# A change to a kernel

A Trainium2 kernel in raw Bass for eight cores. Each change is traced through the code before it is run; then its result is given, and at the end why.

## The inputs

From the reference program:

~~~python
D_MODEL = 1024
BATCH = 16
SEQ = 256
DEPTH = 4
DEC_BATCH = 8
DEC_SEQ = 1024
PAST_LEN = 256
GRID_W = 64
A_W = D_MODEL // 2
NA_HEADS = 8
NA_DH = (D_MODEL // 2) // NA_HEADS
NA_W = NA_HEADS * NA_DH
KH_MAX = 8
KW = 16
QB = 16
KB = QB + KW
POOL_W = D_MODEL // 2
POOL_WINDOWS = (2, 4, 8, 16)
N_POOL_GROUPS = 4
POOL_G = POOL_W // N_POOL_GROUPS
MLA_HEADS = 8
NOPE = 64
ROPE = 32
QK_DIM = NOPE + ROPE
V_DIM = 64
Q_LORA = 384
KV_LORA = 256
ROPE_BASE = 10000.0
MLP_HIDDEN = 4 * D_MODEL
N_EVEN = (DEPTH + 1) // 2
N_ODD = DEPTH // 2
Q_BLOCK = 128
DENSE_KEY_LIMIT = 1024
NEG_INF = -1e30
EPS = 1e-6
kernel_name = "hybrid_dit_prefix_ctx_step"
def setup_inputs(seed: int = 0) -> dict:
    key = jax.random.key(seed)
    ks = jax.random.split(key, 32)
    f32 = jnp.float32
    def nrm(k, shape, scale=1.0):
        return jax.random.normal(k, shape, f32) * scale
    def gain(k, shape):
        return 1.0 + 0.1 * jax.random.normal(k, shape, f32)
    D = D_MODEL
    even_in = 3 * A_W + 3 * NA_W
    odd_in = POOL_W + Q_LORA + KV_LORA + ROPE
    return {
        "x_prompt": nrm(ks[0], (BATCH, SEQ, D)),
        "x_sample": nrm(ks[1], (DEC_BATCH, DEC_SEQ, D)),
        "cache_na_k": nrm(ks[2], (DEC_BATCH, N_EVEN, PAST_LEN, NA_HEADS, NA_DH)),
        "cache_na_v": nrm(ks[3], (DEC_BATCH, N_EVEN, PAST_LEN, NA_HEADS, NA_DH)),
        "cache_mla_ckv": nrm(ks[4], (DEC_BATCH, N_ODD, PAST_LEN, KV_LORA)),
        "cache_mla_kpe": nrm(ks[5], (DEC_BATCH, N_ODD, PAST_LEN, ROPE)),
        "c": nrm(ks[6], (DEC_BATCH, D)),
        "c_ctx": nrm(ks[7], (D,)),
        "ada_w": nrm(ks[8], (DEPTH, D, 6 * D), 0.5 * D ** -0.5),
        "ada_b": nrm(ks[9], (DEPTH, 6 * D), 0.02),
        "norm1_g": gain(ks[10], (DEPTH, D)),
        "norm2_g": gain(ks[11], (DEPTH, D)),
        "mlp_w1": nrm(ks[12], (DEPTH, D, MLP_HIDDEN), D ** -0.5),
        "mlp_w2": nrm(ks[13], (DEPTH, MLP_HIDDEN, D), MLP_HIDDEN ** -0.5),
        "even_w_in": nrm(ks[14], (N_EVEN, D, even_in), D ** -0.5),
        "even_conv_w": nrm(ks[15], (N_EVEN, 3, A_W), 3 ** -0.5),
        "na_q_norm": gain(ks[16], (N_EVEN, NA_DH)),
        "na_k_norm": gain(ks[17], (N_EVEN, NA_DH)),
        "na_rpb": nrm(ks[18], (N_EVEN, NA_HEADS, 2 * KH_MAX - 1, 2 * KW - 1), 0.1),
        "even_w_out": nrm(ks[19], (N_EVEN, A_W + NA_W, D), (A_W + NA_W) ** -0.5),
        "odd_w_in": nrm(ks[20], (N_ODD, D, odd_in), D ** -0.5),
        "pool_w": nrm(ks[21], (N_ODD, N_POOL_GROUPS, POOL_G, POOL_G), POOL_G ** -0.5),
        "pool_scale": gain(ks[22], (N_ODD, POOL_W)),
        "q_a_norm": gain(ks[23], (N_ODD, Q_LORA)),
        "w_q_b": nrm(ks[24], (N_ODD, Q_LORA, MLA_HEADS * QK_DIM), Q_LORA ** -0.5),
        "kv_a_norm": gain(ks[25], (N_ODD, KV_LORA)),
        "w_kv_b": nrm(ks[26], (N_ODD, KV_LORA, MLA_HEADS * (NOPE + V_DIM)), KV_LORA ** -0.5),
        "mla_q_norm": gain(ks[27], (N_ODD, QK_DIM)),
        "mla_k_norm": gain(ks[28], (N_ODD, QK_DIM)),
        "odd_w_out": nrm(ks[29], (N_ODD, POOL_W + MLA_HEADS * V_DIM, D), (POOL_W + MLA_HEADS * V_DIM) ** -0.5),
    }
~~~

## The kernel

This version passes the check below. Parts that the changes do not touch are left out, as marked.

~~~python
from contextlib import ExitStack
import numpy as np
import concourse.bass as bass
import concourse.mybir as mybir
from concourse.bass_utils import run_bass_kernel_spmd
F32 = mybir.dt.float32
BF16 = mybir.dt.bfloat16
AF = mybir.ActivationFunctionType
ALU = mybir.AluOpType
AXX = mybir.AxisListType.X
NCORES = 8
D = 1024
# ... lines 13 to 15 left out
COST = dict(pe=0.0, act=0.62, dve=0.72, pool=1.1, sp=0.1)
class Book:
# ... lines 18 to 25 left out
    def done(self, name, *signal):
        self.total[name] = self.total.get(name, 0) + 1
        self.at[signal] = (name, self.total[name])
        self.by[signal] = self.step
        self.cost[self.step] = self.cost.get(self.step, 0.0) + COST[self.step[0]]
        return self.handle(name), 1
    def columns(self, n):
        self.cost[self.step] = self.cost.get(self.step, 0.0) + max(n / 2400.0 + 0.0025, 0.03)
    def landed(self, name, *signal, mb=1.0):
        self.total[name] = self.total.get(name, 0) + 16
        self.at[signal] = (name, self.total[name])
        self.by[signal] = self.step
        self.cost[self.step] = self.cost.get(self.step, 0.0) + (0.55 if self.step[0] == "pool" else 0.1)
        self.load[signal] = mb
        return self.handle(name), 16
    def after(self, engine, *signals):
        need = {}
        for s in signals:
            if s is None or self.counted is None:
                continue
            self.needs.setdefault(self.step, set()).add(s)
            name, v = self.counted[s]
            if v > self.seen.get((engine, name), 0):
                self.seen[engine, name] = need[name] = v
        return [(self.handle(name), v) for name, v in need.items()]
# ... lines 51 to 54 left out
    def take(self, what, *freed):
        slot = min(range(self.n), key=lambda k: self.until[k])
        self.i += 1
        before, self.freed[slot] = self.freed[slot], freed
        self.until[slot] = max([self.over.get(x, 0.0) for x in freed if x] + [0.001 * self.i])
        self.place[what] = slot
        return slot, before
    def of(self, what):
        return self.place[what] if what in self.place else self.placed.get(what, 0)
# ... lines 64 to 67 left out
        before, self.freed[b] = self.freed[b], freed
# ... lines 69 to 71 left out
    def take(self, zone, until, what, *freed):
        return self.hold(min(zone, key=lambda b: self.until[b]), until, what, *freed)
    def of(self, what):
        return self.place[what] if what in self.place else self.placed.get(what, 0)
# ... lines 76 to 94 left out
def later(book, due):
    due = {s: due.get(s, k) for s, k in book.planned.items()}
    for _ in range(60):
# ... lines 98 to 106 left out
def schedule(book, early):
# ... lines 108 to 110 left out
    over, start, clock, queue = {}, {}, dict(pe=0.0, act=0.0, dve=0.0, pool=0.0, sp=0.0), [0.0]
# ... lines 112 to 129 left out
    while any(heads.values()):
# ... lines 131 to 164 left out
GP = Group("P", [0], 4, [(0, 2), (2, 2)])
GS = Group("S", [1, 2], 8, [(0, 8)])
CPK = (("c", 16), ("adab", 192), ("n1g", 32), ("n2g", 32), ("convw", 24), ("gqna", 2), ("gkna", 2), ("pscale", 8),
       ("qag", 6), ("kvag", 4), ("gqn", 2), ("gkn", 2), ("gqr", 64), ("gkr", 64))
CPN = sum(n for _, n in CPK)
# ... lines 170 to 224 left out
def lay(T, span, steps):
    t0, t1 = span
    whole = sum(c for _, c in steps)
# ... lines 228 to 241 left out
def even_heads_S(l, cost_conv):
    steps = []
    for j in range(4):
        slots = [("cx" if n < 2 else "cb", j + 1, n, k) for n in range(3) for k in range(2)] if cost_conv and j < 3 else []
        for hf in range(2):
            for n, u in enumerate(UNITS[hf]):
                steps.append((("h", "S", l, j, hf, n), unit_cost(u)))
                if slots and n % 2 == 1:
                    kind, jj, w, k = slots.pop(0)
# ... lines 251 to 253 left out
def plan():
    T = {}
    st = []
    for G, w, k in ((GP, 0, 0), (GP, 1, 0), (GS, 0, 0), (GS, 1, 0), (GP, 2, 0), (GS, 0, 1), (GS, 1, 1), (GS, 2, 0)):
# ... lines 258 to 264 left out
        for G in (GP, GS):
            for k in range(G.nb):
                st += [(("cx", G.name, 0, j, k, w), MM) for w in range(2)]
        for G in (GP, GS):
# ... lines 269 to 282 left out
    for G, key in ((GP, "aP"), (GS, "aS")):
# ... lines 284 to 295 left out
    for l in (1, 3):
        for G, key in ((GP, "aP"), (GS, "aS")):
            n, S = G.name, G.name == "S"
            st = []
            def kvb(kb, nt):
                return [(("kn", n, l, kb, j), 1.2 if nt == 4 else 0.7) for j in range(4)] + \
# ... lines 302 to 319 left out
        for G, key in ((GP, "mP"), (GS, "mS")):
# ... lines 321 to 337 left out
        for G in (GP, GS):
# ... lines 339 to 370 left out
                        ("cx", g, l, j, nb - 1, 1))
                for jp in range(2):
                    add("WC", ("wb", own, l, jp), ("even_w_in", l // 2, 8 + jp * 3), T["cb", fi, l, 2 * jp, 0, 2],
                        T["cb", g, l, 2 * jp + 1, nb - 1, 2] + 2, ("cb", g, l, 2 * jp + 1, nb - 1, 2))
    free = {"WC": [0.0] * N_WC, "WB": [0.0] * N_WB, "WA": [0.0] * 8}
    held = {k: [None] * len(v) for k, v in free.items()}
    loads, slot = [], {}
    for t0, res, what, src, t1, freed, ncol in sorted(use, key=lambda u: u[0]):
        room = 6 if what[0] == "ada" and res == "WA" and what[2] >= 8 else len(free[res])
        s = min(range(room), key=lambda x: free[res][x])
        due = max(t0 - (30.0 if what[:2] == ("ada", 0) else LEAD), free[res][s] + 0.3)
        loads.append((due, res, s, what, src, held[res][s], ncol))
        slot[what] = (res, s)
        free[res][s], held[res][s] = max(t1, due), freed
    loads.sort(key=lambda x: x[0])
    return loads, slot
ROUNDS, EARLY = 3, 10.0
SZ, BZ, PZ, JZ = 19008, 13056, 4608, 14592
ARENA_W = SZ + PZ
WA_AT = (4096, 5120, 9984, 11008, 12032, 13056, 6144, 7168)
WB_AT = 8960
def build(depth=4):
    return built()[0]
def built(rounds=ROUNDS, early=EARLY):
    T = plan()
    counted, placed, base, due, over = None, None, {}, {}, {}
    for n in range(rounds + 1):
        for _ in range(12):
            nc, book, rings = program(T, counted, placed, due, over)
            places = {k: r.place for k, r in rings.items()}
            same = counted == book.at and placed == places
            counted, placed, was = book.at, places, due
            due = later(book, base)
            if same and was == due:
                break
        print("round", n, "passes", _ + 1, same)
        if n < rounds:
            base, over = schedule(book, early)
            due = base
            print("scheduled", max(base.values()))
    return nc, book, rings
def program(T, counted, placed, due, over):
    nc = bass.Bass("TRN2", target_bir_lowering=False)
    loads, slot = tiles(T)
    def din(name, shape):
        return nc.dram_tensor(name, list(shape), F32, kind="ExternalInput").ap()
    def dout(name, shape):
        return nc.dram_tensor(name, list(shape), F32, kind="ExternalOutput").ap()
    xin = din("xin", (128, 3, 4096))
    cpk = din("cpk", (128, CPN))
    src = dict(ada_w=din("ada_w", (4, 24, 128, 2048)), mlp_w1=din("mlp_w1", (4, 16, 128, 2048)),
               mlp_w2=din("mlp_w2", (4, 16, 128, 2048)), even_w_in=din("even_w_in", (2, 12, 128, 2048)),
               even_w_out=din("even_w_out", (2, 4, 128, 2048)), odd_w_in=din("odd_w_in", (2, 4, 128, 2048)),
               odd_w_in2=din("odd_w_in2", (2, 128, 1280)), odd_w_out=din("odd_w_out", (2, 4, 128, 2048)))
    rpbx = din("rpbx", (2, 16, 128, 480))
# ... lines 426 to 437 left out
    nak_out = dout("nak_out", (2, 512, 512))
    nav_out = dout("nav_out", (2, 512, 512))
    ckv_out = dout("ckv_out", (2, 256, 512))
    kpe_out = dout("kpe_out", (2, 512, 32))
    with ExitStack() as st:
        book = Book(nc, st, counted, due)
        done, landed, after = book.done, book.landed, book.after
        def sb(name, shape, dt=F32):
            return st.enter_context(nc.sbuf_tensor(name, list(shape), dt))
# ... lines 447 to 460 left out
        RS = sb("RS", (128, 2, 512))
        SQn = sb("SQn", (128, 2, 512), BF16)
        SQ = sb("SQ", (128, 2, 512), BF16)
        NT = sb("NT", (128, 2, 512))
        SM = sb("SM", (128, 4, 8))
        RT = sb("RT", (128, 512))
        RK = sb("RK", (128, 128))
        arena = sb("arena", (128, ARENA_W))
        rings = {}
        def ring(name, n):
            rings[name] = Ring(n, (placed or {}).get(name, {}), over)
            return rings[name]
        banks = rings["banks"] = Banks((placed or {}).get("banks", {}), over)
        rSQn, rSQ, rRN, rRS, rNT, rSM = ring("SQn", 2), ring("SQ", 2), ring("RN", 1), ring("RS", 2), ring("NT", 2), ring("SM", 4)
        def view(lo, shape, dt=F32):
# ... lines 476 to 486 left out
        def slots(lo, n, shape, dt=F32):
            w = 1
            for s in shape[1:]:
                w *= s
            w = w if dt == F32 else (w + 1) // 2
            return [view(lo + k * w, shape, dt) for k in range(n)]
        WSLOT = dict(WC=[WC[:, s, :].rearrange("p (k c) -> p k c", k=8) for s in range(N_WC)],
                     WA=[view(lo, (128, 8, 256), BF16) for lo in WA_AT],
                     WB=slots(WB_AT, N_WB, (128, 8, 256), BF16))
# ... lines 496 to 525 left out
        def mlp_mem(G, l):
            m = Mem()
            lo = 0 if G.name == "S" else SZ
            m.hid = slots(lo, 2, (128, 8, G.n), BF16)
            n = 3 if G.name == "S" else 2
            m.msk = slots(lo + 8 * G.n, n, (128, 512), BF16)
            m.rmsk = ring("msk%s%d" % (G.name, l), n)
            return m
        def values(m, V):
            m.V = V
            m.vpair = lambda vt: V[:, vt * 4:vt * 4 + 4, :].rearrange("p j (s e) -> p j s e", e=64)[:, :, 0:3:2, :]
            m.vo = lambda vt, h: V[:, vt * 4 + h // 2, (h % 2) * 64:(h % 2) * 64 + 128]
        def even_mem(G, l):
            m, n = Mem(), G.name
            S = n == "S"
            lo = 0 if S else SZ
            m.q, m.k, m.aT = slots(lo, 3, (128, 4, G.n), BF16)
            lo = 6 * G.n if S else (JZ if l == 0 else BZ)
            nv = G.nt + (2 if S else 0)
            values(m, view(lo, (128, nv * 4, 192), BF16))
            lo += nv * 384
            m.cg, m.ub = slots(lo, 2, (128, G.n))
            lo += 2 * G.n
            if S:
                m.kc = view(lo, (128, 4, 256), BF16)
# ... lines 551 to 556 stand in the diff
                m.tt, m.rtt = slots(lo + 960, 2, (128, 4, 960), BF16), ring("tt%d" % l, 2)
            m.att = m.q
            return m
        def odd_mem(G, l):
            m, n = Mem(), G.name
            S = n == "S"
            nk = (256 if S else 0) + G.n
            lo = 0 if S else SZ
            m.KT = view(lo, (96, 8, nk), BF16)
            m.QT = view(lo + 4 * nk, (96, 8, G.n), BF16)
            lo += 4 * nk + 4 * G.n
            if not S:
                m.wk = view(lo, (128, 2, 512), BF16)
                lo = BZ
            nv = nk // 128
            values(m, view(lo, (128, nv * 4, 192), BF16))
            lo += nv * 384
            z1 = lo
            if S:
                m.wk = view(lo, (128, 2, 512), BF16)
                lo += 512
            m.wq = view(lo, (128, 3, 768), BF16)
            m.wv = view(lo + 1152, (128, 2, 512), BF16)
            lo += 1664
            m.ck = view(lo, (128, 2, 512), BF16)
            m.ql = view(lo + 512, (128, 3, 512), BF16)
            m.qt, m.rqt = slots(lo + 1280, 2, (128, 8, 96), BF16), ring("qt%s%d" % (n, l), 2)
            m.kp, m.rkp = slots(lo + 2048, 2, (128, 192), BF16), ring("kp%s%d" % (n, l), 2)
            m.sqq, m.rsqq = slots(lo + 2240, 2, (128, 384), BF16), ring("sqq%s%d" % (n, l), 2)
# ... lines 586 to 597 left out
            m.Pr, m.rPr = slots(lo + 1536, k, (128, 1024 if S else 512), BF16), ring("Pr%s%d" % (n, l), k)
# ... lines 599 to 603 left out
        AM = {(G.name, l): (odd_mem if l % 2 else even_mem)(G, l) for G in (GP, GS) for l in range(DEPTH)}
# ... lines 605 to 611 left out
        tms = slots(0, 8, (128, 512))
# ... lines 613 to 642 left out
        def free_V(G, l):
            if l == 0:
                return [("ada", 0, 7)] if G is GS else []
            if G is GS:
                return [("mf", "S", l - 1, 1, 7), ("epv", l, 3, 1)]
            return [("osv", l - 1, 7, 9)]
        def free_conv(G, l):
            return free_V(G, l) if l or G is GP else [("ada", 0, 19)]
# ... lines 651 to 667 left out
        def tensor(pe):
# ... lines 669 to 733 left out
            def out_proj(G, l):
                g, m = G.name, AM[G.name, l]
                lo, hi = (m.pool, m.att) if l % 2 else (m.aT, m.att)
                for k in range(G.nb):
                    for n in range(8):
# ... lines 739 to 745 left out
                        wt, sl = tile("wo", g, l, n // 2), slice(k * 512, (k + 1) * 512)
                        for kc in range(8):
                            i = mm(bank(b), wt[:, kc, n % 2 * 128:n % 2 * 128 + 128], lo[:, kc, sl] if kc < 4 else hi[:, kc - 4, sl], kc == 0, kc == 7)
                        i.then_inc(*done("attention output in PSUM", *lab))
            def qk_groups(G, l):
                for which, k, j in qk_order(G, l):
# ... lines 752 to 760 left out
                    i.then_inc(*done("queries and keys in PSUM", *lab))
# ... lines 762 to 769 left out
            def v_groups(G, l):
                own = "PS" if l == 0 else G.name
                for vt in range(G.nt):
                    yield T["v", G.name, l, vt]
                    lab = ("v", G.name, l, vt)
                    b, before = banks.take(ATT, T["v", G.name, l, vt] + 3.2, lab, ("V",) + lab[1:], ("vo",) + lab[1:] if G.name == "P" else None)
# ... lines 776 to 782 left out
                    i.then_inc(*done("values in PSUM", *lab))
# ... lines 784 to 811 left out
            def even_P_scores(l):
                m = AM["P", l]
                for j in range(4):
                    for s in range(2):
                        yield T["h", "P", l, j, s]
                        lab = (l, j, s)
                        sc, before = pair_banks(j * 2 + s, T["h", "P", l, j, s] + 2.0, ("eps",) + lab, ("epx",) + lab)
                        for w in after("pe", *before, ("qkn", "P", l, 0, 0, j), ("qkc", l, j)):
# ... lines 820 to 824 left out
                        i.then_inc(*done("scores in PSUM", "eps", *lab))
            def even_P_sums(l):
                m = AM["P", l]
                for j in range(4):
                    for s in range(2):
# ... lines 830 to 837 left out
                        for a in range(2):
                            for c in range(2):
                                i = mm(bank(4 + a)[:, s * 256:(s + 1) * 256], m.vo(s * 2 + c, 2 * j + a),
# ... lines 841 to 864 left out
            def even_S_sums(l):
                m = AM["S", l]
                for j in range(4):
                    for hf in range(2):
                        for n, (kind, rg, b) in enumerate(UNITS[hf]):
# ... lines 870 to 880 left out
                            for a in range(2):
                                if kind == "c":
                                    i = mm(bank(4 + a), m.vo(vt, 2 * j + a), p[:, a * 512:(a + 1) * 512], n == 0, False, True)
                                else:
                                    c, r0, r1, u, i0 = rg
                                    av = bank(4 + a).rearrange("p (r x) -> p r x", x=64)
                                    i = mm(av[:, r0 - 8 * hf:r1 - 8 * hf, b * 24:b * 24 + 40], m.vo(vt, 2 * j + a),
                                           p[:, a * 512:a * 512 + (r1 - r0) * 40].rearrange("p (r x) -> p r x", x=40), False, n == 7, True)
                            i.then_inc(*done("attention sums in PSUM", "esv", *lab))
            def latents(G, l):
                g, S = G.name, G.name == "S"
                for k in range(G.nb):
                    hb = blk(G.tbs[k])
                    for kind, n in (("lk", 2), ("lq", 3)):
                        for c in range(n):
                            if kind == "lq" and c == 0:
# ... lines 897 to 906 left out
                                i.then_inc(*done("rotary keys in PSUM", *lab))
# ... lines 908 to 932 left out
            def key_groups(G, l):
                g, m = G.name, AM[G.name, l]
                for kb in ((0, 1, 2) if g == "S" else (0,)):
                    ncol = 256 if g == "S" and kb == 0 else 512
                    nt = ncol // 128
                    for j in range(4):
                        yield T["kn", g, l, kb, j]
                        lab = ("kn", g, l, kb, j)
                        b, before = banks.take(ATT, T["kn", g, l, kb, j] + 2.4, lab, ("knq",) + lab[1:], ("knK", g, l, kb, 2 * j), ("knK", g, l, kb, 2 * j + 1))
# ... lines 942 to 945 left out
                        i.then_inc(*done("keys in PSUM", *lab))
                    for t in range(nt):
# ... lines 948 to 954 left out
                        i.then_inc(*done("values in PSUM", *lab))
            def key_sums(G, l):
                g = G.name
                for kb in ((0, 1, 2) if g == "S" else (0,)):
                    nt = 2 if g == "S" and kb == 0 else 4
                    for j in range(4):
                        yield T["kn", g, l, kb, j] + LAG["ks"]
                        before = ()
                        if j == 0:
                            b, before = banks.take(ATT, T["kn", g, l, kb, 3] + LAG["kr"] + 0.6, ("kst", g, l, kb), ("rk", g, l, kb))
# ... lines 965 to 978 left out
                    i.then_inc(*done("turned keys in PSUM", "kT", g, l, kb))
# ... lines 980 to 1063 left out
            def odd_S_sums(l):
                m = AM["S", l]
                for h in range(8):
                    for c in range(10):
# ... lines 1068 to 1075 left out
                        for u in range(2):
                            i = mm(bank(4 + u), m.vo(c, h), p[:, u * 512:(u + 1) * 512], c == 0, c == 9, True)
# ... lines 1078 to 1090 left out
            def odd_P_sums(l):
                m = AM["P", l]
                for h in range(8):
                    for s in range(2):
# ... lines 1095 to 1101 left out
                        for c in range(2):
                            i = mm(bank(4 + h % 2)[:, s * 256:(s + 1) * 256], m.vo(2 * s + c, h), p[:, c * 256:(c + 1) * 256], c == 0, c == 1, True)
# ... lines 1104 to 1138 left out
        def scalar(act):
# ... lines 1140 to 1144 left out
            def rstd(name, what, npsum, need, inv_n, freed):
                s, before = (rRN if what[0] == "rstd" else rRS).take(what, freed)
                o = RT[:, :] if what[0] == "rstd" else RS[:, s, :]
                for w in after("act", *before, need, ("eps",)):
# ... lines 1149 to 1168 left out
            def norm_shifts(G, l, which, k):
# ... lines 1170 to 1173 left out
                for kc in range(8):
# ... lines 1175 to 1182 left out
                    else:
                        tm = NT[:, rNT.of(("tm",) + N + (kc,)), :]
# ... lines 1185 to 1223 left out
            def v_copies(G, l):
                g, m = G.name, AM[G.name, l]
                for vt in range(G.nt):
                    if G is GS and vt % 2:
                        continue
                    yield T["v", g, l, vt] + (2.75 if G is GP else 1.95)
                    for w in after("act", ("vo", g, l, vt) if G is GP else ("v", g, l, vt), *free_V(G, l)):
                        act.wait_ge(*w)
                    act.activation(out=m.vpair(vt), in_=psum("v", g, l, vt).rearrange("p (j s e) -> p j s e", j=4, s=2), func=AF.Copy).then_inc(
                        *done("values by ACT", "V", g, l, vt))
            def conv_copies(G, l, j):
                g, m, i = G.name, AM[G.name, l], l // 2
                for k in range(G.nb):
                    yield T["cx", g, l, j, k, 0] + MM + 0.2
                    sl = slice(k * 512, (k + 1) * 512)
                    o, x = m.cg[:, sl], psum("cx", g, l, j, k, 0)
                    need = [("aT", g, l, k, j - 1)] if j else free_conv(G, l)
                    for w in after("act", ("cx", g, l, j, k, 0), *need):
                        act.wait_ge(*w)
                    act.activation(out=rows(o) if G is GS else o, in_=grid(x) if G is GS else x, func=AF.Copy).then_inc(
                        *done("conv copies", "cg", g, l, j, k))
                yield T["cx", g, l, j, G.nb - 1, 1] + MM + 1.3
                for w in after("act", *[("ub", g, l, j, k) for k in range(G.nb)]):
                    act.wait_ge(*w)
                act.activation(out=m.cg[:, :], in_=m.ub[:, :], func=AF.Copy, scale=cw[:, i, 1, j:j + 1]).then_inc(*done("conv centre", "cw", g, l, j))
            def even_P_exps(l):
                m = AM["P", l]
                for j in range(4):
                    for s in range(2):
# ... lines 1253 to 1259 stand in the diff
            def tables(l):
                m = AM["S", l]
                for j in range(4):
                    for u in range(4):
                        yield T["h", "S", l, j, 0, 0] - LAG["tab"] + u * 0.7
                        a, b = u // 2, u % 2
                        if u == 0:
                            x, before = m.rtt.take(("tab", l, j), ("esm", l, j, 1, 7))
                            for w in after("act", *before):
                                act.wait_ge(*w)
                        for w in after("act", ("stg", l, j, u)):
                            act.wait_ge(*w)
                        act.activation(out=m.tt[x][:, a * 2, b * 480:b * 480 + 480], in_=m.stg[m.rstg.of(("stg", l, j, u))], func=AF.Exp).then_inc(
                            *done("bias tables", "tab", l, j, u))
            def even_S_exps(l):
                m = AM["S", l]
                for j in range(4):
                    for hf in range(2):
                        for n, (kind, rg, bb) in enumerate(UNITS[hf]):
                            yield T["h", "S", l, j, hf, n] + 0.5
                            lab = (l, j, hf, n)
                            x, before = m.rPr.take(("esx",) + lab, ("esv",) + lab)
                            for w in after("act", *before, ("ess",) + lab):
                                act.wait_ge(*w)
# ... lines 1284 to 1307 left out
            def rotary_key_copies(G, l):
                g, m = G.name, AM[G.name, l]
                for k in range(G.nb):
# ... lines 1311 to 1315 left out
                    act.activation(out=m.kraw[:, v0:v0 + 4, :], in_=psum("kpe", g, l, k)[:, 0:128].rearrange("p (q d) -> p q d", q=4), func=AF.Copy).then_inc(
                        *done("rotary keys", "kraw", g, l, k))
            def key_squares(G, l):
                g, m = G.name, AM[G.name, l]
                for kb in ((0, 1, 2) if G is GS else (0,)):
                    ncol = 256 if G is GS and kb == 0 else 512
                    c0 = vt0(G, kb) * 128
                    for j in range(4):
                        yield T["kn", g, l, kb, j] + 0.7
                        lab = (g, l, kb, j)
                        s, before = rSQ.take(("knq",) + lab, ("kst",) + lab)
                        for w in after("act", *before, ("kn",) + lab):
                            act.wait_ge(*w)
                        x = psum("kn", *lab)
# ... lines 1330 to 1332 left out
                        act.activation(out=m.KT[0:64, 2 * j, c0:c0 + ncol], in_=x[0:64, 0:ncol], func=AF.Copy, scale=gkn_sb[0:64, l // 2:l // 2 + 1]).then_inc(
                            *done("keys by ACT", "knK", g, l, kb, 2 * j))
            def value_copies(G, l):
                g, m = G.name, AM[G.name, l]
                for kb in ((0, 1, 2) if G is GS else (0,)):
                    for t in range(2 if G is GS and kb == 0 else 4):
# ... lines 1339 to 1344 left out
                        act.activation(out=m.vpair(vt), in_=psum("kv", g, l, kb, t).rearrange("p (j s e) -> p j s e", j=4, s=2), func=AF.Copy).then_inc(
                            *done("values by ACT", "V", g, l, vt))
            def key_rstd(G, l):
                g, m = G.name, AM[G.name, l]
                for k, kb in enumerate((0, 1, 2) if G is GS else (0,)):
                    nt, v0 = (2 if G is GS and kb == 0 else 4), vt0(G, kb)
                    yield T["kn", g, l, kb, 0]
# ... lines 1352 to 1356 left out
                    yield T["kn", g, l, kb, 3] + LAG["kr"]
                    f = m.rk[:, v0:v0 + nt, :].rearrange("p t h -> p (t h)")
                    for w in after("act", ("rks", g, l, kb), ("eps",)):
# ... lines 1360 to 1373 left out
            def query_squares(G, l):
                g, m = G.name, AM[G.name, l]
                for tt in range(G.nt):
# ... lines 1377 to 1384 left out
                    for w in after("act", ("qss", g, l, tt, 1), ("eps",)):
# ... lines 1386 to 1450 left out
        def vector(dve):
            def setup():
# ... lines 1453 to 1459 left out
                dve.memset(eps_sb[:], EPS).then_inc(*done("constants", "eps"))
# ... lines 1461 to 1483 left out
            def norm_scales(G, l, which, k):
# ... lines 1485 to 1493 left out
                else:
                    for kc in range(8):
                        yield htime(G, l, which, k, kc)
                        s, before = rNT.take(("tm",) + N + (kc,), ("h",) + N + (kc,))
# ... lines 1498 to 1500 left out
                        dve.scalar_tensor_tensor(out=NT[:, s, :], in0=yT[:, kc, blk(tb)], scalar=A[:, l, kc, G.m:G.m + 1], in1=r,
# ... lines 1502 to 1540 left out
                        yield T["mf", g, l, k, n] + MM + 0.3
                        y_update(G, l, n, tb, psum("mf", g, l, k, n), 40, ("ym", g, l, k, n), 0,
                                 [("mf", g, l, k, n), ("ym", g, l, 2, 3, G.nb - 1, 1)])
            def out_proj(G, l):
                g = G.name
                for k, tb in enumerate(G.tbs):
                    for n in range(8):
                        yield T["o", g, l, k, n] + MM + 0.3
                        last = ("ym", g, l - 1, G.nb - 1, 7) if l else None
                        y_update(G, l, n, tb, psum("o", g, l, k, n), 16, ("yo", g, l, k, n), 0, [("o", g, l, k, n), last, ("mod", l, 11)])
            def head_scales(G, l):
                g, m = G.name, AM[G.name, l]
                for h, k, b, ready, t in heads_of(G, l):
                    yield t + LAG["av"] + 2.6
                    pn = slice(0, 64) if h % 2 == 0 else slice(64, 128)
                    r = RS[pn, rRS.of(("hr", g, l, k, h)), :]
                    need = [] if l % 2 == 0 else [("u", g, l, G.nt - 1)]
                    for w in after("dve", ("hr", g, l, k, h), *need):
                        dve.wait_ge(*w)
                    dve.tensor_tensor(out=m.att[pn, h // 2, k * 512:(k + 1) * 512], in0=bank(b)[pn, :], in1=r, op=ALU.mult).then_inc(
                        *done("attention", "att", g, l, k, h))
            def qk_scales(G, l):
                for which, k, j in qk_order(G, l):
                    g, m, i = G.name, AM[G.name, l], l // 2
                    lab, sl = (g, l, which, k, j), slice(k * 512, (k + 1) * 512)
# ... lines 1566 to 1572 stand in the diff
                        dve.wait_ge(*w)
                    gain = (gqna_sb if which == 0 else gkna_sb)[:, i:i + 1]
                    if which == 0 and G is GS:
                        for b in range(2):
# ... lines 1577 to 1583 stand in the diff
                g, m = G.name, AM[G.name, l]
                for vt in range(G.nt):
# ... lines 1586 to 1595 stand in the diff
                        dve.tensor_copy(out=m.vpair(vt), in_=x.rearrange("p (j s e) -> p j s e", j=4, s=2)).then_inc(
                            *done("values by DVE", "V", g, l, vt))
            def conv(G, l, j):
                g, m, i = G.name, AM[G.name, l], l // 2
                S = G is GS
                for k in range(G.nb):
                    yield T["cx", g, l, j, k, 1] + MM + 0.3
                    sl, x = slice(k * 512, (k + 1) * 512), psum("cx", g, l, j, k, 1)
                    o, c = m.ub[:, sl], m.cg[:, sl]
                    if S:
                        o, c, x = rows(o), rows(c), grid(x)
                    prev = ("cw2", g, l, j - 1) if j else None
                    for w in after("dve", ("cx", g, l, j, k, 1), ("cg", g, l, j, k), prev):
                        dve.wait_ge(*w)
                    dve.tensor_tensor(out=o, in0=x, in1=c, op=ALU.mult).then_inc(*done("conv products", "ub", g, l, j, k))
                yield T["cx", g, l, j, G.nb - 1, 1] + MM + 2.4
                for tap, name in ((0, "cw0"), (2, "cw2")):
                    parts = [(0, 1024)] if S else [(0, 256), (256, 512)]
                    for w in after("dve", ("cw" if tap == 0 else "cw0", g, l, j)):
                        dve.wait_ge(*w)
                    for (a, b) in parts:
                        o = m.cg[:, a + 1:b] if tap == 0 else m.cg[:, a:b - 1]
                        u = m.ub[:, a:b - 1] if tap == 0 else m.ub[:, a + 1:b]
                        ins = dve.scalar_tensor_tensor(out=o, in0=u, scalar=cw[:, i, tap, j:j + 1], in1=o, op0=ALU.mult, op1=ALU.add)
                    ins.then_inc(*done("conv taps", name, g, l, j))
                for k in range(G.nb):
                    yield T["cb", g, l, j, k, 2] + MM + 0.3
                    sl, x = slice(k * 512, (k + 1) * 512), psum("cb", g, l, j, k, 2)
                    o, c = m.aT[:, j, sl], m.cg[:, sl]
# ... lines 1625 to 1662 left out
            def latent_scales(G, l):
                g, m, i = G.name, AM[G.name, l], l // 2
                for k in range(G.nb):
                    for kind, n in (("lk", 2), ("lq", 3)):
                        for c in range(n):
# ... lines 1668 to 1677 left out
                            else:
                                s, before = rNT.take(("lkn", l, c), ("ckp", l, c), ("ckvst", l, c))
                                o, need = NT[:, s, :], before
# ... lines 1681 to 1683 left out
            def keys(G, l):
                g, m, i = G.name, AM[G.name, l], l // 2
                for kb in ((0, 1, 2) if G is GS else (0,)):
                    ncol, nt, v0 = (256, 2, 0) if G is GS and kb == 0 else (512, 4, vt0(G, kb))
                    c0 = v0 * 128
                    yield T["kn", g, l, kb, 0] + 0.5
# ... lines 1690 to 1696 left out
                    for j in range(4):
                        yield T["kn", g, l, kb, j] + 1.9
                        for w in after("dve", ("knK", g, l, kb, 2 * j), ("gains",), *free_odd(G, l)):
                            dve.wait_ge(*w)
                        dve.tensor_scalar(out=m.KT[0:64, 2 * j + 1, c0:c0 + ncol], in0=psum("kn", g, l, kb, j)[64:128, 0:ncol],
                                          scalar1=gkn_sb[64:128, i:i + 1], scalar2=None, op0=ALU.mult).then_inc(*done("keys by DVE", "knK", g, l, kb, 2 * j + 1))
                    yield T["kn", g, l, kb, 3] + LAG["kr"] - 0.5
# ... lines 1704 to 1712 left out
            def value_copies(G, l):
                g, m = G.name, AM[G.name, l]
                for kb in ((0, 1, 2) if G is GS else (0,)):
                    for t in range(2 if G is GS and kb == 0 else 4):
# ... lines 1717 to 1722 left out
                        dve.tensor_copy(out=m.vpair(vt), in_=psum("kv", g, l, kb, t).rearrange("p (j s e) -> p j s e", j=4, s=2)).then_inc(
                            *done("values by DVE", "V", g, l, vt))
# ... lines 1725 to 1773 left out
            for G in (GP, GS):
                for l in range(DEPTH):
# ... lines 1776 to 1780 left out
                    else:
                        threads += [latent_scales(G, l), keys(G, l), value_copies(G, l), query_sums(G, l), query_scales(G, l), turned_queries(G, l),
                                    u_copies(G, l), pool_scales(G, l)]
            together(book, "dve", *threads)
        def gpsimd(pool):
# ... lines 1786 to 1793 left out
            def norm_shifts(G, l, which, k):
# ... lines 1795 to 1797 left out
                for kc in range(8):
# ... lines 1799 to 1803 left out
                    o, tm = hT[:, kc, blk(tb)], NT[:, rNT.of(("tm",) + N + (kc,)), :]
                    pool.tensor_scalar(out=grid(o) if blocks else o, in0=rows(tm) if blocks else tm, scalar1=mod[:, l, sh0 + kc, G.m:G.m + 1], scalar2=1.0,
                                       op0=ALU.add, op1=ALU.mult).then_inc(*done("GpSimd h", "h", *N, kc))
            def first_loads():
                for tb in range(3):
                    yield (-2.0, 36.0, 46.0)[tb]
                    pool.dma_start(out=yT[:, :, blk(tb)], in_=xin[:, tb].rearrange("p (c t) -> p c t", c=8)).then_inc(*landed("x%d loaded" % tb, "x", tb, mb=2.0))
                yield 60.0
                pool.dma_start(out=ident[:], in_=IDd).then_inc(*landed("ident loaded", "ident", mb=0.1))
            def weights():
                for due, res, s, what, key, before, ncol in loads:
# ... lines 1815 to 1825 left out
                    x = src[key[0]][key[1]] if key[2] is None else src[key[0]][key[1], key[2]]
                    pool.dma_start(out=WSLOT[res][s][:, :, 0:ncol], in_=x.rearrange("p (k c) -> p k c", k=8)).then_inc(
                        *landed("%s%d loaded" % (res, s), "tile", *what))
            def free_WB(what):
                l = what[2]
                return [("esv", l, 3, 1, 7)] if l % 2 == 0 else [("osv", l, 7, 9)]
            def value_ones(G, l):
                t = T["v", G.name, l, 0] if l % 2 == 0 else T["kn", G.name, l, 0, 0]
                yield t - 1.0
                for w in after("pool", *(free_odd(G, l) if l % 2 else free_V(G, l))):
                    pool.wait_ge(*w)
                pool.memset(AM[G.name, l].V[:, :, 64:128], 1.0).then_inc(*done("ones beside values", "Vones", G.name, l))
            def even_caches(l):
                m, i = AM["S", l], l // 2
                yield T["v", "S", l, 7] + 2.0 if l else SPAN["c0"][0] + 3.0
                for w in after("pool", *(free_conv(GS, l) + free_V(GS, l))):
                    pool.wait_ge(*w)
                pool.dma_start(out=m.kc, in_=nakT[i].rearrange("p (c t) -> p c t", c=4)).then_inc(*landed("cached keys loaded", "kc", l, mb=0.5))
                for s in range(2):
                    pool.dma_start(out=m.V[:, 32:40, s * 128:s * 128 + 64], in_=nav[i][:, s * 512:(s + 1) * 512].rearrange("p (v e) -> p v e", v=8)).then_inc(
                        *landed("cached values loaded", "nav", l, mb=0.25))
            def key_copies(l):
                m = AM["P", l]
                for j in range(4):
# ... lines 1850 to 1856 stand in the diff
                yield t - 9.0
                for w in after("pool", *free_odd(G, l)):
                    pool.wait_ge(*w)
                if G is GS:
                    pool.dma_start(out=m.ck[:, :, 0:256], in_=ckvT[i].rearrange("p (k c) -> p k c", k=2)).then_inc(*landed("cached latents loaded", "ckc", l, mb=0.25))
                pool.dma_start(out=m.wk, in_=wkb[i].rearrange("p (k c) -> p k c", k=2)).then_inc(*landed("key weights loaded", "wk", g, l, mb=0.5))
                pool.dma_start(out=m.wv, in_=wvb[i].rearrange("p (k c) -> p k c", k=2)).then_inc(*landed("value weights loaded", "wv", g, l, mb=0.5))
                yield t - 2.0
                pool.dma_start(out=m.wq, in_=wqb[i].rearrange("p (k c) -> p k c", k=3)).then_inc(*landed("query weights loaded", "wq", g, l, mb=1.1))
            def pool_loads(G, l):
                g, m, i = G.name, AM[G.name, l], l // 2
                yield T["u", g, l, 0] + 3.0
                for w in after("pool", *free_u(G, l), *free_odd(G, l)):
                    pool.wait_ge(*w)
                pool.dma_start(out=m.PA.rearrange("p a t -> p (a t)"), in_=PAd).then_inc(*landed("pool windows loaded", "PA", g, l))
                pool.dma_start(out=m.pw.rearrange("p a t -> p (a t)"), in_=poolw[i]).then_inc(*landed("pool maps loaded", "pw", g, l))
            def rotation_tables(l):
                m, i = AM["S", l], l // 2
                gq_b = lambda a, b: gqr_sb[:, i, a:b].unsqueeze(1).broadcast_to([128, 8, b - a])
                yield T["kn", "S", l, 0, 0] + 1.0
                for w in after("pool", ("cs", l), ("gains",), *free_odd(GS, l)):
                    pool.wait_ge(*w)
                cosv, sinv, TQ = m.cs[:, 0], m.cs[:, 1], m.TQ
                pool.tensor_tensor(out=TQ[:, 0, :, 0:16], in0=cosv, in1=gq_b(0, 16), op=ALU.mult)
# ... lines 1881 to 1886 left out
            def latent_copies(l):
                m = AM["P", l]
                for c in range(2):
# ... lines 1890 to 1892 left out
                    pool.tensor_copy(out=m.ck[:, c, :], in_=NT[:, rNT.of(("lkn", l, c)), :]).then_inc(*done("P latents", "ckp", l, c))
            def rotary_keys(G, l):
                g, m, i = G.name, AM[G.name, l], l // 2
                for kb in ((0, 1, 2) if G is GS else (0,)):
# ... lines 1897 to 1899 left out
                    yield T["kn", g, l, kb, 0] + 0.6
# ... lines 1901 to 1907 left out
                    if G is GP or kb == 0:
                        pool.tensor_tensor(out=kpv, in0=kr, in1=gk, op=ALU.mult).then_inc(*done("rotated keys", "kp", g, l, kb))
# ... lines 1910 to 1924 left out
                    pool.tensor_tensor(out=kpv[:, :, 16:32], in0=m1[:, :, 16:32], in1=m2[:, :, 16:32], op=ALU.add).then_inc(
                        *done("rotated keys", "kp", g, l, kb))
# ... lines 1927 to 1956 left out
                        threads += [key_copies(l)] if G is GP else [even_caches(l)]
                    else:
                        threads += [odd_loads(G, l), pool_loads(G, l), rotary_keys(G, l), rotary_queries(G, l)]
                        threads += [latent_copies(l)] if G is GP else [rotation_tables(l)]
            together(book, "pool", *threads)
        def sync(sp):
            stores = []
            def first_load():
                yield -3.0
                sp.dma_start(out=cst[:], in_=cpk).then_inc(*landed("constants loaded", "cst"))
            def table_loads(l):
                m, i = AM["S", l], l // 2
                for j in range(4):
                    for u in range(4):
                        yield T["h", "S", l, j, 0, 0] - LAG["tab"] - 5.0 + u * 0.7
                        s, before = m.rstg.take(("stg", l, j, u), ("tab", l, j, u))
                        for w in after("sp", *before, *free_tables(l)):
                            sp.wait_ge(*w)
                        sp.dma_start(out=m.stg[s], in_=rpbx[i, 4 * j + u]).then_inc(*landed("bias table %d loaded" % s, "stg", l, j, u))
            def odd_loads(l):
                m, i = AM["S", l], l // 2
                yield T["kn", "S", l, 0, 0] - 9.0
                for w in after("sp", *free_odd(GS, l)):
                    sp.wait_ge(*w)
# ... lines 1981 to 2001 stand in the diff
                    yield T["lk", "P", l, 0, 1] + LAG["ln"] + 0.8 * c + 1.0
                    for w in after("sp", ("lkn", "P", l, 0, c)):
                        sp.wait_ge(*w)
                    s = rNT.of(("lkn", l, c))
                    sp.dma_start(out=ckv_out[i, c * 128:(c + 1) * 128, :], in_=NT[:, s, :]).then_inc(*landed("NT%d stored" % s, "ckvst", l, c))
                yield T["kpe", "P", l, 0] + 8.0
                for w in after("sp", ("kraw", "P", l, 0)):
                    sp.wait_ge(*w)
                sp.dma_start(out=kpe_out[i].rearrange("(q p) d -> p q d", p=128), in_=m.kraw[:, 0:4, :]).then_inc(*landed("rotary keys stored", "kpest", l))
            def y_stores(G):
                for k, tb in enumerate(G.tbs):
                    for x in range(2):
                        n0 = x * 4
                        yield T["mf", G.name, 3, k, n0 + 3] + 3.5
                        for w in after("sp", ("ym", G.name, 3, k, n0 + 3)):
                            sp.wait_ge(*w)
                        sp.dma_start(out=y_out[:, n0:n0 + 4, blk(tb)], in_=yT[:, n0:n0 + 4, blk(tb)]).then_inc(
                            *landed("y stored", "yst", G.name, k, x))
            threads = [first_load(), y_stores(GP), y_stores(GS)]
            for l in (0, 2):
                threads += [table_loads(l), even_stores(l), value_stores(l)]
            for l in (1, 3):
                threads += [odd_loads(l), latent_stores(l)]
            together(book, "sp", *threads)
            ends = [("yst", G.name, k, x) for G in (GP, GS) for k in range(G.nb) for x in range(2)]
            ends += [("nakst", l, j) for l in (0, 2) for j in range(4)] + [("navst", l, vt) for l in (0, 2) for vt in range(4)]
            ends += [("ckvst", l, c) for l in (1, 3) for c in range(2)] + [("kpest", l) for l in (1, 3)]
            for w in after("sp", *ends):
                sp.wait_ge(*w)
# ... lines 2031 to 2088 left out
def _prep_core(inp, sh, c):
# ... lines 2090 to 2098 left out
    m["cpk"] = np.ascontiguousarray(np.concatenate([cp[k] for k, _ in CPK], 1))
# ... lines 2100 to 2106 left out
def kernel(**inputs):
# ... lines 2108 to 2117 left out
    res = run_bass_kernel_spmd(nc, in_maps, core_ids=list(range(NCORES)))
# ... lines 2119 to 2125 left out
    for c in range(NCORES):
# ... lines 2127 to 2129 left out
        for s in range(2):
            nak[2 * c + s] = np.asarray(R[c]["nak_out"])[:, :, s * 256:(s + 1) * 256].transpose(0, 2, 1).reshape(2, 256, 8, 64)
            nav[2 * c + s] = np.asarray(R[c]["nav_out"])[:, s * 256:(s + 1) * 256].reshape(2, 256, 8, 64)
# ... lines 2133 to 2135 left out
~~~

## The check

Each version is built for the chip and then run in the instruction-level simulator with its race detector on. The run must end, and the outputs must be finite and agree with the reference within bounds. A version can fail by a data race, a semaphore race, a deadlock, NaN or inf, wrong values, a read of memory that it has not written, or a refusal by the build. The simulator fills memory that was never written with NaN and refuses most reads of bytes that still belong to an earlier tile. The race detector takes semaphore waits and drains, with what follows from them, as order. Queue order serves between TensorE's matmuls and transposes, except in the row-tile case below; on another engine it does not order a compute instruction's write after an earlier compute instruction's read, whatever the distance. It also counts as data races, when nothing orders them, two engines on one PSUM bank and 32-partition quadrant, reads included; two matmuls from different row tiles of one tiling mode into one bank and quadrant; and two Pool instructions in which different Q7 cores both read or both write the same 16 partitions, the cores being counted from each operand's start partition. A wait on an engine's compute instruction covers its earlier compute instructions. Most reads of SBUF or PSUM bytes last written under another tensor's name are refused, padding included.

## Change 1, to the kernel above

~~~diff
--- before.py
+++ after.py
@@ -551,6 +551,8 @@
                 lo += 512
             m.Pr = slots(lo, 3 if S else 2, (128, 1024), BF16)
             m.rPr = ring("Pr%s%d" % (n, l), 3 if S else 2)
+            if not S:
+                m.stage, m.rstage = slots(lo, 2, (128, 512)), ring("stage%d" % l, 2)
             lo += 512 * (3 if S else 2)
             if S:
                 m.stg, m.rstg = slots(lo, 2, (128, 480)), ring("stg%d" % l, 2)
@@ -1253,7 +1255,8 @@
                         yield T["h", "P", l, j, s] + 0.55
                         lab = (l, j, s)
                         x, before = m.rPr.take(("epx",) + lab, ("epv",) + lab)
-                        for w in after("act", *before, ("eps",) + lab, *free_V(GP, l)):
+                        stored = [("nakst", l, n) for n in range(4)] + [("navst", l, n) for n in range(4)]
+                        for w in after("act", *before, ("eps",) + lab, *free_V(GP, l), *stored):
                             act.wait_ge(*w)
                         b = banks.of(("eps",) + lab)
                         act.activation(out=m.Pr[x], in_=ps[:, b * 512:(b + 2) * 512], func=AF.Exp).then_inc(*done("exps", "epx", *lab))
@@ -1566,7 +1569,8 @@
                     yield T["qk", g, l, which, k, j] + LAG["qkn"]
                     r, x = RS[:, rRS.of(("qkr",) + lab), :], psum("qk", *lab)
                     if which == 1 and G is GP:
-                        s, before = rNT.take(("kn", l, j), ("qkc", l, j), ("nakst", l, j))
+                        s, before = m.rstage.take(("kn", l, j), ("qkc", l, j), ("nakst", l, j))
+                        before = list(before) + free_V(G, l)
                     else:
                         before = ()
                     for w in after("dve", ("qkr",) + lab, ("gqna",), *before, *free_q(G, l)):
@@ -1577,7 +1581,7 @@
                             ins = dve.scalar_tensor_tensor(out=rows(m.q[:, j, sl])[:, :, b], in0=grid(x)[:, :, b], scalar=gain, in1=grid(r)[:, :, b],
                                                            op0=ALU.mult, op1=ALU.mult)
                     else:
-                        o = m.q[:, j, sl] if which == 0 else (m.k[:, j, sl] if G is GS else NT[:, s, :])
+                        o = m.q[:, j, sl] if which == 0 else (m.k[:, j, sl] if G is GS else m.stage[s])
                         ins = dve.scalar_tensor_tensor(out=o, in0=x, scalar=gain, in1=r, op0=ALU.mult, op1=ALU.mult)
                     ins.then_inc(*done("normed queries and keys", "qkn", *lab))
             def v_copies(G, l):
@@ -1586,10 +1590,10 @@
                     yield T["v", g, l, vt] + 1.95
                     x = psum("v", g, l, vt)
                     if G is GP:
-                        s, before = rNT.take(("vo", l, vt), ("navst", l, vt))
-                        for w in after("dve", ("v", g, l, vt), *before):
+                        s, before = m.rstage.take(("vo", l, vt), ("navst", l, vt))
+                        for w in after("dve", ("v", g, l, vt), *before, *free_V(G, l)):
                             dve.wait_ge(*w)
-                        dve.tensor_copy(out=NT[:, s, :], in_=x).then_inc(*done("P values for the store", "vo", g, l, vt))
+                        dve.tensor_copy(out=m.stage[s], in_=x).then_inc(*done("P values for the store", "vo", g, l, vt))
                     elif vt % 2:
                         for w in after("dve", ("v", g, l, vt), *free_V(G, l)):
                             dve.wait_ge(*w)
@@ -1850,7 +1854,7 @@
                     yield T["qk", "P", l, 1, 0, j] + LAG["qkn"] + 1.0
                     for w in after("pool", ("qkn", "P", l, 1, 0, j), *free_q(GP, l)):
                         pool.wait_ge(*w)
-                    pool.tensor_copy(out=m.k[:, j, :], in_=NT[:, rNT.of(("kn", l, j)), :]).then_inc(*done("P keys", "qkc", l, j))
+                    pool.tensor_copy(out=m.k[:, j, :], in_=m.stage[m.rstage.of(("kn", l, j))]).then_inc(*done("P keys", "qkc", l, j))
             def odd_loads(G, l):
                 g, m, i = G.name, AM[G.name, l], l // 2
                 t = T["kn", "S", l, 0, 0] if G is GS else T["lk", g, l, 0, 0]
@@ -1981,21 +1985,21 @@
                 sp.dma_start(out=m.kraw[:, 0:2, :], in_=kpec[i].rearrange("p (c d) -> p c d", c=2)).then_inc(*landed("cached rotary keys loaded", "krc", l))
                 sp.dma_start(out=m.cs.rearrange("p a t d -> p (a t d)"), in_=CSd).then_inc(*landed("rotation tables loaded", "cs", l))
             def even_stores(l):
-                i = l // 2
+                i, m = l // 2, AM["P", l]
                 for j in range(4):
                     yield T["qk", "P", l, 1, 0, j] + LAG["qkn"] + 1.0
                     for w in after("sp", ("qkn", "P", l, 1, 0, j)):
                         sp.wait_ge(*w)
-                    s = rNT.of(("kn", l, j))
-                    sp.dma_start(out=nak_out[i, j * 128:(j + 1) * 128, :], in_=NT[:, s, :]).then_inc(*landed("NT%d stored" % s, "nakst", l, j))
+                    s = m.rstage.of(("kn", l, j))
+                    sp.dma_start(out=nak_out[i, j * 128:(j + 1) * 128, :], in_=m.stage[s]).then_inc(*landed("P keys %d stored" % s, "nakst", l, j))
             def value_stores(l):
-                i = l // 2
+                i, m = l // 2, AM["P", l]
                 for vt in range(4):
                     yield T["v", "P", l, vt] + 2.8
                     for w in after("sp", ("vo", "P", l, vt)):
                         sp.wait_ge(*w)
-                    s = rNT.of(("vo", l, vt))
-                    sp.dma_start(out=nav_out[i, vt * 128:(vt + 1) * 128, :], in_=NT[:, s, :]).then_inc(*landed("NT%d stored" % s, "navst", l, vt))
+                    s = m.rstage.of(("vo", l, vt))
+                    sp.dma_start(out=nav_out[i, vt * 128:(vt + 1) * 128, :], in_=m.stage[s]).then_inc(*landed("P values %d stored" % s, "navst", l, vt))
             def latent_stores(l):
                 i, m = l // 2, AM["P", l]
                 for c in range(2):
~~~

### Trace

1. The diff, hunk by hunk:
 - Memory: for the P group in even layers, `m.stage` is two float32 [128,512] slots at the same `lo` as `m.Pr`, with ring `stage%d`.
 - `even_P_exps`: the ACT wait list gains `nakst` 0..3 and `navst` 0..3 of the layer.
 - `qk_scales`: the P-key output takes a slot of `m.rstage` instead of `rNT`, adds `free_V`, and writes `m.stage[s]`.
 - `v_copies`: the P value copy goes to `m.stage[s]`, with `free_V` added.
 - `key_copies`: Pool reads `m.stage`.
 - `even_stores`, `value_stores`: the DMAs read `m.stage`; semaphores become `P keys %d stored` and `P values %d stored`.

2. Overlay size. `slots` gives a float32 [128,512] a width of 512 words, and a bf16 [128,1024] also 512. For P, `Pr` is two slots, 1024 words, followed by `lo += 512 * (3 if S else 2)`. So `stage[0]` is exactly `Pr[0]` and `stage[1]` exactly `Pr[1]`. There is no growth.

3. Who owned those bytes before, layer 0? V starts at JZ = 14592 and takes 4*384 = 1536 words; `cg` and `ub` take 1024. The stage begins at 17152 and ends at 18176, below SZ = 19008. The tms slots end at 4096 and the highest WA slot at 14080. `free_V(GP, 0)` is empty, which fits. S's layer-0 table slots (6144+3840+2048+512+1536 = 14080, then 960, then two of 1920) reach 18880 and do overlap. They already had to follow P's `Pr`, through `free_tables`, whose body is left out; stage accesses come before the `Pr` use.

4. Layer 2. V starts at BZ = 13056, so the stage is 15616..16640. The earlier occupant is S's odd layer 1 (latents and query temporaries among them). `free_V` gives `("osv", 1, 7, 9)`, S's last attention sum on PE, and the new DVE writes wait on it in both hunks. The query and key temporaries feed the scores before that sum. Where odd `m.att` and `m.pool` lie is left out; nothing printed puts them here, and `cg`, just below, is guarded by the same signal.

5. Slot reuse. There are eight takes per layer: `kn` 0..3 and `vo` 0..3, all by DVE. If the keys are taken first and the slots alternate, the third take is slot 0 again, with before = `("qkc", l, 0), ("nakst", l, 0)`, both readers of the first. With `vo` the sole reader is the store, and `navst` is listed. The DVE waits on `*before` in both branches. `list(before) + free_V(G, l)` is well formed, since `before` is a tuple or list and `free_V` returns a list.

6. Do the exps overwrite a stage slot too early? ACT `(l,0,0)` writes `Pr[x]`. Its waits include all eight stores, so every DMA read has landed, and hence every DVE write. `after` keeps the maximum value per semaphore name, so a later count is not lost.

7. Is the other reader, Pool's `qkc`, covered? Scores `(l, j, s)` wait on `("qkc", l, j)` of their own j only. The exps for j = 0 therefore hold `qkc` 0, while `qkc` 1..3 are not in `stored`. The store of key 3 depends on `qkn` 3, not on Pool's copy. If a `kn` were the last user of a slot, Pool's read and the ACT write would be unordered, which would be a data race.

8. That depends on the take order. If all keys come before the values, run it: kn0 slot 0, kn1 slot 1, kn2 slot 0, kn3 slot 1, vo0 slot 0 (waits `qkc` 2 and `nakst` 2), vo1 slot 1 (waits `qkc` 3), vo2, vo3. `navst` then implies `qkc` 3 through the DVE write, and kn2 and kn3 implied `qkc` 0 and 1. With end times from `over`, vo0 takes the earlier-free slot and its own later end sends vo1 to the other. So both slots end with a value, and ACT's wait closes the hole transitively.

9. Do keys come first? The plan lines for the even layer are left out. Indirectly: in layer 2 S's V waits for P's attention through `free_V`, while its queries and keys use `free_q`; and the threads are written qk first, then v. Keys first is the likelier reading, but no printed line settles it.

10. Deadlock? ACT's exps now wait for all four values and keys. PE must issue every `v` and `qk` group before anything that needs an exp. The sums of s = 1 already need values 2 and 3, and the j = 3 keys feed the last scores, so an early placement of both is natural. `later` pushes due times behind recorded needs, and `after` records the new ones. In layer 2 the key scaling now holds its PSUM bank until `osv(1,7,9)`. P's conv writes into `cg` already wait for that same signal, so no printed line shows a cycle.

11. Semaphores. Two key stores share `P keys 0 stored`. The second store follows `qkn` of the next occupant, which waited for the first store, so the two are never in flight together. Layer 2's stores follow layer 0's exps through later work. The Trainium skill warns about two DMAs in flight on one semaphore; that does not arise here. Values have their own name.

12. Legality. DVE reads PSUM and writes float32 SBUF; Pool reads SBUF float32 and writes bf16 `m.k`; the DMA source is SBUF. All reads are under the arena's name after a DVE write in the same step chain. `rNT.of(("kn"...` has no remaining use in the hunks. Latent stores still use `NT%d stored`.

13. Weighing. The riskiest access is the ACT write of `Pr` over a stage slot Pool may still be reading. `s, before = m.rstage.take(("vo", l, vt), ("navst", l, vt))`, with its waits on the previous holder's `qkc`, closes it when values follow keys, which is probable. A pass is forecast, with a data race as the main alternative.

Verdict before the run: it passes the check (chance of passing: 68 in 100).

### Result

The version failed with a data race.

~~~text
RaceCondition: Single-core race (core 0)
WRITE(arena) without proper synchronization with prior op READ(arena) which is Pool instruction #395, but this WRITE is only synchronized with Pool instructions through #390.
Prior Instruction I-24849 :  PL TensorCopy out=[dt.bfloat16@arena_set+41088:[[47232, 128], [1, 512]]] in=[dt.float32@arena_set+15616:[[23616, 128], [1, 512]]]  update:S[P keys]++1
Current Instruction I-18088 : ACT Activation out=[dt.bfloat16@arena_set+31232:[[47232, 128], [1, 1024]]] in=[dt.float32@psall_set:[[4096, 128], [1, 1024]], 0, 1, 0] func=ActivationFunctionType.Exp  update:S[exps]++1
~~~

## Trying a fix

Step 7 names this race. In layer 2, ACT `Activation` writes `Pr[0]` (bf16 31232, word 15616), while Pool #395 reads `stage[0]` there for key 2 (output word 20544). ACT is ordered only through Pool #390. The wait list needs `qkc` 0..3, whatever the take order.

~~~diff
--- before.py
+++ after.py
@@ -1256,5 +1256,5 @@
                         lab = (l, j, s)
                         x, before = m.rPr.take(("epx",) + lab, ("epv",) + lab)
-                        stored = [("nakst", l, n) for n in range(4)] + [("navst", l, n) for n in range(4)]
+                        stored = [(e, l, n) for e in ("nakst", "navst", "qkc") for n in range(4)]
                         for w in after("act", *before, ("eps",) + lab, *free_V(GP, l), *stored):
                             act.wait_ge(*w)
~~~

Every reader of a stage slot, the eight stores and the four Pool copies, now precedes the first exp, so `Pr` is safe for any slot order. The added Pool waits could close a cycle if a Pool instruction ahead of a key copy needs these exps, but the copies need only the scaled keys, which the stores already required. A second hidden overlap around the stage remains the smaller risk. Chance of passing: 80 in 100.

The patched version passed the check.

The pass confirms that the missing `qkc` waits were the fault. The patch cures it; the patched version was not run on a chip. It gives up any overlap of the first exps with the later key copies, an overlap that was unsafe in a shared slot. The forecast says that the copies "need only the scaled keys", but `key_copies` also waits on `*free_q(GP, l)`, a wait that the key scalings already have. The try also says that the wait list "needs `qkc` 0..3, whatever the take order". The four copies count in order on one semaphore, `P keys`, so `after` makes at most one wait of them, for `qkc` 3. Where a value follows in both slots, its wait would already order the copies.

## Why change 1 failed

The rule is in the code: every reader of a shared slot must be ordered, directly or through other waits, before the slot's new owner writes. The store of a key and its Pool copy both follow its `qkn`, and neither follows the other. In the kernel before the change the keys stood in `NT`, which the exps never write.

A chip could be harmed too: the Trainium skill's architecture overview says engines run independently and unsynchronised access to one memory is a real hazard, so key 2 could be overwritten before its copy. Not run.

The trace in hindsight. Step 7 found the very pair: "`qkc` 1..3 are not in `stored`". Step 8 then closed it: "So both slots end with a value, and ACT's wait closes the hole transitively." That assumed keys before values, and also that the `over` times spread the values over both slots. Step 9 admitted that "no printed line settles it", yet step 13 used it as the closing line. Keys taken last is a likely order in the failing build, but the plan lines are left out.

The printed code was enough to show the hole, though not to settle the order of takes. Safety needed an order from Pool's `qkc` 2 to the first exps. The scores carry only their own j, and `take` picks a slot by `min(range(self.n), key=lambda k: self.until[k])`, which promises no value in each slot after the keys. A hole protected only by a placement that no printed line fixes should have been forecast as a data race. The patched version needs no such promise.

The overlay and address sums of steps 2 to 4 recount correctly. The sentence in step 6 that all stores have landed is true, but stores are not the only readers. Step 3's "stage accesses come before the `Pr` use" has the same gap: the change gives the first exps no direct wait on Pool's later copies.

To carry over. When a staging buffer is laid over another buffer, list every reader of each staged slot, compute engines as well as stores, and find for each an order, by a direct wait or through other waits, before the new owner's first write to that slot. Do not let a ring's placement or an order of takes that is only assumed stand in for it.
